# A change to a kernel

A Trainium2 kernel in Tile. Each change is traced through the code before it is run; then its result is given, and at the end why.

## The inputs

From the reference program:

~~~python
D_MODEL = 1024
BATCH = 1
SEQ = 256
DEPTH = 2
N_HEADS = 16
HEAD_DIM = 64
N_KV_HEADS = 4
ROT_DIM = HEAD_DIM // 4
ROPE_THETA = 500000.0
MOBA_BLOCK = 256
MOBA_TOPK = 3
MOBA_QCHUNK = 32
WINDOW = 128
D_FF = 2816
CONV_W = 3
N_A = DEPTH // 2
N_B = DEPTH - N_A
EPS = 1e-6
NEG = -1e30
DEPTH_2 = 1
CHUNK = 64
A_HEADS = 8
A_DK = 128
A_DV = 256
CONV_W_2 = 4
B_HEADS = 4
B_DK = 256
B_DV = 512
ROPE_BASE = 10000.0
D_FF_2 = 4 * D_MODEL
A_QK = A_HEADS * A_DK
A_V = A_HEADS * A_DV
B_QK = B_HEADS * B_DK
B_V = B_HEADS * B_DV
IN_SIZES = (A_QK, A_QK, A_V, A_V, A_HEADS, A_HEADS, B_QK, B_QK, B_V, B_V, D_MODEL, D_MODEL)
D_IN = sum(IN_SIZES)
_drawn_inputs = setup_inputs
def setup_inputs(seed=0):
    out = dict(first_inputs(seed))
    for name, value in second_inputs(seed + 1).items():
        if name != "x":
            out[name + "_2"] = value
    return out
def setup_inputs(seed=0):
    import zlib
    import numpy as np
    out = dict(_drawn_inputs(seed))
    spreads = {}
    factors = {'attn_norm': 8.0, 'kv_norm': 8.0, 'sinks_b': 46.691, 'ffn_norm': 2.977, 'conv_b': 5.948}
    for name, (base, spread) in spreads.items():
        noise = np.random.default_rng([zlib.crc32(name.encode()), seed]).standard_normal(out[name].shape)
        drawn = base * np.exp(spread * noise) if base else spread * noise
        out[name] = __import__('jax').numpy.asarray(drawn.astype(out[name].dtype))
    for name, factor in factors.items():
        out[name] = (out[name] * factor).astype(out[name].dtype)
    return out
~~~

## The kernel

This version passes the check below. Parts that the changes do not touch are left out, as marked.

~~~python
from contextlib import ExitStack
import numpy as np
import concourse.bass as bass
import concourse.tile as tile
from concourse import mybir
from concourse._compat import with_exitstack
F32 = mybir.dt.float32
F32R = mybir.dt.float32r
BF = mybir.dt.bfloat16
I32 = mybir.dt.int32
U8 = mybir.dt.uint8
AF = mybir.ActivationFunctionType
OP = mybir.AluOpType
def pause(n):
    for _ in range(n):
        yield
T = 256
D = 1024
EPS = 1e-6
LEVELS = 5
LA = 3
# ... lines 22 to 37 stand in the diff
       ("invf", 1), ("sgn", 1)]
CST = [("ident", 128), ("le", 128), ("gt", 128), ("decw", 4 * 256), ("cosb", 256), ("sinb", 256)]
def offsets(spec):
    out, o = {}, 0
    for n, w in spec:
        out[n] = (o, o + w)
        o += w
    return out, o
PRM_O, PRM_N = offsets(PRM)
CST_O, CST_N = offsets(CST)
PRM_A = PRM_O["cw0"][0]
CST_A = CST_O["decw"][0]
@with_exitstack
def body(ctx: ExitStack, tc: tile.TileContext, a):
    nc = tc.nc
    V, S, PE, G = nc.vector, nc.scalar, nc.tensor, nc.gpsimd
    ctx.enter_context(tc.manual_schedule())
    one = ctx.enter_context(tc.tile_pool(name="one", bufs=1))
    wk = ctx.enter_context(tc.tile_pool(name="wk", bufs=2))
    ps = ctx.enter_context(tc.tile_pool(name="ps", bufs=1, space=bass.MemoryType.PSUM))
    def T1(shape, dt=F32, name=None):
        return one.tile(shape, dt, name=name)
    def TW(shape, tag, bufs=2, dt=F32):
        return wk.tile(shape, dt, name=tag, tag=tag, bufs=bufs)
    side = {"n": 0, "dbusy": False}
    taken = {"w": [], "s": [], "d": []}
    BANKS = {"w": 2, "s": 2, "d": 4}
    def PT(tag="side"):
        if tag == "side":
            age = {t: taken[t][-BANKS[t]] if len(taken[t]) >= BANKS[t] else 0 for t in "sd"}
            tag = "s" if side["dbusy"] or deferred or age["s"] <= age["d"] else "d"
# ... lines 69 to 75 stand in the diff
    prm, cst = T1([128, PRM_N], name="prm"), T1([128, CST_N], name="cst")
    lvl = T1([128, LEVELS, 32], U8, "lvl")
    def P_(n, i=None):
        lo, hi = PRM_O[n]
        return prm[:, lo:hi] if i is None else prm[:, lo + i:lo + i + 1]
# ... lines 81 to 93 stand in the diff
    V.memset(mhalf, -0.5)
    half = T1([128, 2], name="half")
    V.memset(half, 0.5)
    EPS2 = T1([128, 2], name="EPS2")
    V.memset(EPS2, EPS)
    def bc(ap, n):
        return ap[:, None, :].to_broadcast([ap.shape[0], n, ap.shape[1]])
    def v2(t):
        return t.rearrange("p (a b) -> p a b", a=2)
    def mm(out, lhsT, rhs, start, stop):
        PE.matmul(out, lhsT, rhs, start=start, stop=stop, skip_group_check=True)
    def cp(eng, out, in_, scale=None):
        if eng == "S":
            S.activation(out, in_, AF.Copy, scale=scale) if scale is not None else S.copy(out, in_)
        elif scale is None:
            V.tensor_copy(out, in_)
        else:
            V.tensor_scalar(out, in_, scale, None, op0=OP.mult)
    def tr(out, in_):
        PE.transpose(out, in_, ident)
    chunks, pieces, halves = [], [], []
# ... lines 115 to 119 left out
    class Chunk:
        def __init__(self, src, cols, npieces, mm, pre=None, post=None):
            self.src, self.cols, self.np, self.mm = src, cols, npieces, mm
            self.pre, self.post = pre, post or {}
            self.bank = None
            self.g = min(2, npieces)
    def add(ck):
        ck.i = len(chunks)
        chunks.append(ck)
        return ck
    def order():
        for ck in chunks:
# ... lines 132 to 135 left out
        for i, (ck, s) in enumerate(pieces):
            last_of[where[ck.i, s]] = i
    def emit_dma(n):
        ck, s = halves[n]
# ... lines 140 to 142 left out
        nc.sync.dma_start(raws[n][:, :w], ck.src[:, c:c + w])
    def emit_hi(n):
        ck, s = halves[n]
        w = ck.cols // ck.np * ck.g
        hi = TW([128, 1024], "hi", LA + 1, F32R)
        S.activation(hi[:, :w], raws[n][:, :w], AF.Copy)
        parts[n] = [hi, w]
    def emit_lo(n, c):
        hi, w = parts[n][:2]
        if c == 0:
            parts[n].append(TW([128, 1024], "lo", LA + 1, F32R))
        lo = parts[n][2]
        c = slice(c, min(c + 512, w))
# ... lines 156 to 161 left out
    def load_w():
        emit_dma(state["dma"])
        state["dma"] += 1
    def ahead(i):
        while state["dma"] < len(halves) and state["dma"] < state["lo"] + RAW:
            load_w()
        done = False
        if state["lo"] < state["hi"]:
            state["part"] = emit_lo(state["lo"], state["part"])
            done = True
# ... lines 172 to 174 left out
        if state["hi"] < len(halves) and (state["hi"] < LA + 1 or last_of[state["hi"] - LA - 1] < i):
            emit_hi(state["hi"])
            state["hi"] += 1
            done = True
        return done
    def weights(i, ck, s):
# ... lines 181 to 183 left out
        hi, lo = parts[n][0], parts[n][-1]
        w = ck.cols // ck.np
        c = slice(s % ck.g * w, s % ck.g * w + w)
# ... lines 187 to 190 left out
    def start(gen):
        active.append(gen)
        return gen
    def step(gen):
        running.append(gen)
        try:
            next(gen)
        except StopIteration:
            active.remove(gen)
        running.pop()
    def others():
        for g in list(active):
            if g in active and g not in running:
                step(g)
    def drain(gen):
        while gen in active:
            step(gen)
# ... lines 208 to 216 left out
    zn = [0]
    def free(*tags):
        for t in tags:
            used[t] -= 1
    def wbank(more=0):
        if len(deferred) >= 4:
            drain(cur["stat"])
            late(1)
        wn[0] += 1
# ... lines 226 to 232 stand in the diff
        while deferred and n:
            deferred.pop(0)()
            n -= 1
    def wpost(post):
        def f(bank):
            if waiting():
                deferred.append(lambda: post(bank))
            else:
                late()
                post(bank)
        return f
# ... lines 244 to 246 left out
    def products(todo, xl_last=False):
        for j in (0, 2, 1) if xl_last else (0, 1, 2):
            for o, a0, a1, b0, b1, first, last in todo:
                mm(o, *((a0, b0), (a0, b1), (a1, b0))[j], first and j == 0, last and j == 2)
    def W_chunk(src, xs, post, pre=None, bank=None):
        def m(ck, s, hi, lo):
            xh, xl = xs
            if s == 0:
                ck.bank = PT(bank) if bank else wbank()
            todo = []
            for kk in range(2):
                k = 2 * s + kk
                for f in range(2):
                    c = slice(kk * 256 + f * 128, kk * 256 + f * 128 + 128)
                    todo.append((ck.bank[:, f * T:(f + 1) * T], hi[:, c], lo[:, c], xh[:, k], xl[:, k], k == 0 and f == 0, k == 7))
            products(todo, s == 0 and 0)
        return add(Chunk(src, 2048, 4, m, pre, {3: lambda ck: wpost(post)(ck.bank)}))
    def X_chunk(src, xs, post, pre=None):
        def m(ck, s, hi, lo):
            xh, xl = xs
            if s == 0:
                ck.bank = wbank()
            todo = []
            for kk in range(2):
                k = 2 * s + kk
                for t in range(2):
                    c = slice(kk * T, kk * T + T)
                    tt = slice(t * 128, t * 128 + 128)
                    todo.append((ck.bank[:, t * T:(t + 1) * T], xh[:, k, tt], xl[:, k, tt], hi[:, c], lo[:, c], k == 0 and t == 0, k == 7))
            products(todo, True)
        return add(Chunk(src, 2048, 4, m, pre, {3: lambda ck: wpost(post)(ck.bank)}))
    def N_chunk(src, xs, n, post):
        def m(ck, s, hi, lo):
            xh, xl = xs
            ck.bank = PT("d")
            o = ck.bank[:n, :T]
            for k in range(8):
                c = slice(k * n, k * n + n)
                mm(o, hi[:, c], xh[:, k], k == 0, False)
                mm(o, hi[:, c], xl[:, k], False, False)
                mm(o, lo[:, c], xh[:, k], False, k == 7)
        return add(Chunk(src, 8 * n, 1, m, None, {0: lambda ck: wpost(post)(ck.bank)}))
    class DGroup:
        pass
    def D_chunk(grp, src, c, n, ops, post=None, pre=None, done=None):
        def m(ck, s, hi, lo):
            if c == 0:
                if s == 0:
                    grp.banks = [None] * 4
                    side["dbusy"] = True
                grp.banks[s] = PT("d")
            todo = []
            for kk in range(2):
                for f in range(2):
                    w = slice(kk * 256 + f * 128, kk * 256 + f * 128 + 128)
                    todo.append((grp.banks[s][:, f * T:(f + 1) * T], hi[:, w], lo[:, w], *ops(2 * c + kk),
                                 c == 0 and kk == 0 and f == 0, c == n - 1 and kk == 1))
            products(todo)
        p = {}
        def dpost(s):
            if s == 3:
                side["dbusy"] = False
            post(s, grp.banks[s])
# ... lines 310 to 312 left out
        elif done is not None:
            p[3] = lambda ck: done(c)
        return add(Chunk(src, 2048, 4, m, pre, p))
    def D_tail(grp, src, n, ops, post, pre=None):
        for j in range(2):
            def m(ck, s, hi, lo, j=j):
                bank = grp.banks[2 * j + s // 2]
                todo = []
                for kk in range(2):
                    for f in range(2):
                        w = slice(kk * 256 + f * 128, kk * 256 + f * 128 + 128)
                        todo.append((bank[:, f * T:(f + 1) * T], hi[:, w], lo[:, w],
                                     *ops(2 * (n - 2) + 2 * (s % 2) + kk), False, s % 2 == 1 and kk == 1))
                products(todo)
            def dpost(b):
                if b == 3:
                    side["dbusy"] = False
                post(b, grp.banks[b])
            add(Chunk(src[j], 2048, 4, m, pre if j == 0 else None,
                      {1: lambda ck, j=j: dpost(2 * j), 3: lambda ck, j=j: dpost(2 * j + 1)}))
    def W_pair(src, xs, posts):
        xh, xl = xs
        banks = []
        def mk(j):
            def m(ck, s, hi, lo):
                k = 4 * j + s
                if k == 0:
                    banks.extend([wbank(), wbank(1)])
                todo = []
                for g in range(2):
                    for f in range(2):
                        c = slice(g * 256 + f * 128, g * 256 + f * 128 + 128)
                        todo.append((banks[g][:, f * T:(f + 1) * T], hi[:, c], lo[:, c], xh[:, k], xl[:, k],
                                     k == 0 and f == 0, k == 7))
                products(todo, k == 0)
            return m
        def done(ck):
            for g in range(2):
                wpost(posts[g])(banks[g])
        add(Chunk(src[0], 2048, 4, mk(0)))
        add(Chunk(src[1], 2048, 4, mk(1), None, {3: done}))
    def X_pair(src, xs, posts):
        xh, xl = xs
        banks = []
        def mk(j):
            def m(ck, s, hi, lo):
                k = 4 * j + s
                if k == 0:
                    banks.extend([wbank(), wbank(1)])
                todo = []
                for t in range(2):
                    tt = slice(t * 128, t * 128 + 128)
                    todo.append((banks[t], xh[:, k, tt], xl[:, k, tt], hi, lo, k == 0, k == 7))
                products(todo, True)
            return m
        def done(ck):
            for t in range(2):
# ... lines 370 to 375 stand in the diff
        S.activation(hi, xT[:, k], AF.Copy, scale=g)
        V.scalar_tensor_tensor(lo, xT[:, k], g, hi.bitcast(F32), op0=OP.mult, op1=OP.subtract)
    def split(src, hi, lo):
        S.activation(hi, src, AF.Copy)
        yield
        V.tensor_tensor(lo, src, hi.bitcast(F32), op=OP.subtract)
    class Norm:
        def __init__(self, tag="nacc"):
            self.acc, self.tag = None, tag
        def room(self, b):
            if b == 0:
                self.acc = TW([128, 512], self.tag, RING.get(self.tag, 1))
                return self.acc
            return TW([128, 512], "sq")
        def feed(self, b, sq):
            if b in (1, 2):
                V.tensor_tensor(self.acc, self.acc, sq, op=OP.add)
            if b == 2:
                V.tensor_tensor(self.acc[:, :T], self.acc[:, :T], self.acc[:, T:], op=OP.add)
            self.sq = sq
        def sums(self, out):
            sum_ch(out, [self.acc[:, :T], self.sq[:, :T], self.sq[:, T:]])
    def sum_ch(out, parts):
        for t in range(2):
            for j in range(0, 128, 32):
                for i, x in enumerate(parts):
                    c = t * 128 + j
                    mm(out[j:j + 32, t:t + 1], x[:, c:c + 32], ones, i == 0, i == len(parts) - 1)
    def square(src, sq=None):
        if sq is None:
            sq = TW([128, 512], "sq")
        S.activation(sq, src, AF.Square)
        return sq
    def rows(tok, n, bank):
        for t in range(n):
            tr(bank[:, t * 128:t * 128 + 128], tok[:, t:t + 1].to_broadcast([128, 128]))
    RB = T1([128, T], name="RB")
    RTOK = T1([128, 2], name="RTOK")
    def renorm():
# ... lines 415 to 418 left out
        for k in range(0, 8, 2):
            yield from pause(N_RN[k // 2])
            xn[k] = hold([128, 2, T], "qn")
            V.tensor_tensor(xn[k], TG[:, k:k + 2], bc(RB, 2), op=OP.mult)
            S.activation(XH[:, k:k + 2], xn[k], AF.Copy)
# ... lines 424 to 426 left out
    def stat(norm):
        ni[0] += 1
        n = ni[0]
        yield from pause(N_SY[n])
        p = PT("s")
        norm.sums(p)
        m = TW([128, 2], "tok2", 4)
        V.tensor_scalar(m, p[:, :2], 1.0 / D, EPS, op0=OP.mult, op1=OP.add)
        G.tensor_tensor(RTOK, m, mhalf[:, :2], op=OP.pow)
        yield from pause(N_STAT[n])
        p = PT("s")
        rows(RTOK, 2, p)
        S.copy(RB, p[:, :T])
    cur = {}
    ni = [0]
    CT, ST = T1([128, T], name="CT"), T1([128, T], name="ST")
    CR, SR = T1([128, T], name="CR"), T1([128, T], name="SR")
    def angles():
        posi, kq, pf, ang = SR.bitcast(I32), CR, CT, ST
        yield from pause(4)
# ... lines 447 to 451 left out
        V.tensor_scalar(ang, pf, P_("invf"), None, op0=OP.mult)
        yield from pause(4)
        V.tensor_scalar(kq, ang, float(np.float32(0.15915494309189535)), MAGIC, op0=OP.mult, op1=OP.add)
        V.tensor_scalar(kq, kq, MAGIC, None, op0=OP.subtract)
        yield from pause(4)
# ... lines 457 to 461 left out
        yield from pause(3)
        S.activation(CT, pf, AF.Sin)
        S.activation(ST, ang, AF.Sin)
        yield from pause(3)
        V.tensor_scalar(ST, ST, P_("sgn"), None, op0=OP.mult)
        masks2()
    def rope_rows():
        V.tensor_tensor(CR, CT, RB, op=OP.mult)
        V.tensor_tensor(SR, ST, RB, op=OP.mult)
    def rope(bank, out, C, S_):
        sw, t1 = TW([128, 512], "u"), TW([128, 512], "y")
        V.stream_shuffle(sw, bank, mask=SWAP)
        V.tensor_tensor(v2(t1), v2(bank), bc(C, 2), op=OP.mult)
        V.tensor_tensor(v2(sw), v2(sw), bc(S_, 2), op=OP.mult)
        V.tensor_tensor(out, v2(t1), v2(sw), op=OP.add)
    MF, MW = T1([128, 256], BF, "MF"), T1([128, 256], BF, "MW")
    identb = T1([128, 128], BF, "identb")
# ... lines 479 to 493 left out
    def attend(q, k, v, slot, window=False, sink=None, delay=0, done=False):
        yield from pause(delay + 1)
# ... lines 496 to 498 left out
        e = [TW([128, 384], "h", HB) for _ in range(2)]
        qbs = ((0, slice(0, 128), MW[:, 128:256]), (1, slice(128, 384), MW if window else MF))
        for h in range(2):
            r = slice(64 * h, 64 * h + 64)
            b = PT()
            mm(b[:, 0:128], q[r, 0:128], k[r, 0:128], True, False)
            mm(b[:, 128:384], q[r, 128:256], k[r, 0:256], True, False)
            for qb, c, m in qbs:
                i = 2 * h + qb
                V.tensor_tensor_reduce(e[h][:, c], b[:, c], m, 0.125, -3e38 if sink is None else P_("sinks", sink + h),
                                       op0=OP.add, op1=OP.max, accum_out=mx[:, i:i + 1])
        if done:
            free("qk")
        V.tensor_scalar(nm, mx, -1.0, None, op0=OP.mult)
        for h in range(2):
            for qb, c, _ in qbs:
                i = 2 * h + qb
                S.activation(e[h][:, c], e[h][:, c], AF.Exp, bias=nm[:, i:i + 1], accum_out=sums[:, i:i + 1])
        if sink is not None:
            es = TW([128, 4], "es", 4)
            for h in range(2):
                S.activation(es[:, 2 * h:2 * h + 2], nm[:, 2 * h:2 * h + 2], AF.Exp,
                             bias=P_("sinks", sink + h))
        yield from pause(2)
# ... lines 523 to 526 left out
        for h in range(2):
            for qb, c in ((0, slice(0, 128)), (1, slice(128, 384))):
                i = 2 * h + qb
                cp("V", e[h][:, c], e[h][:, c], ri[:, i:i + 1])
        yield from pause(1)
        pT = [TW([128, 384], "h", HB) for _ in range(2)]
        for h in range(2):
            b = PT()
            for i in range(3):
                tr(b[:, i * 128:i * 128 + 128], e[h][:, i * 128:i * 128 + 128])
            cp("S", pT[h], b[:, :384])
        yield from pause(1)
        b = PT()
        for h in range(2):
            o = slice(64 * h, 64 * h + 64)
            mm(b[o, 0:256], v(0, h), pT[h][:, 0:256], True, False)
            mm(b[o, 128:256], v(1, h), pT[h][:, 256:384], False, True)
        o = TW([128, T], "e")
        cp("S", o, b[:, :T])
        yield from split(o, *slots(slot))
    VA = REG[:, 0:2048].rearrange("p (t c) -> p t c", t=2)
    xs0 = (XH, XL)
# ... lines 549 to 573 stand in the diff
    def feed(b, *p, **kw):
        fed[b] = start(feed_x(b, *p, **kw))
        step(fed[b])
# ... lines 577 to 590 stand in the diff
            if j == 0:
                drain(cur["ang"])
                rope_rows()
            qk = hold([128, 2, T], "qk")
            rope(bank, qk, CR, SR)
            att[j] = start(attend(qk[:, 0], qk[:, 1],
# ... lines 597 to 607 stand in the diff
        if s == 3:
            start_stat(norm)
    def o_post(norm, gain):
        return lambda s, bank: resid(norm, s, bank, gain)
    def need(*js):
        def f():
            for j in js:
                while j not in att:
                    others()
                drain(att[j])
# ... lines 618 to 622 left out
    D_tail(g0, a["wo0t"], 4, slots, o_post(nf0, "g_ffn0"), need(4, 5, 6, 7))
    def evac(u, bank, raw):
        if raw:
            V.tensor_tensor(u, v2(bank), bc(RB, 2), op=OP.mult)
        else:
            cp("S", u, v2(bank))
    def tables():
        lvli = REG[:, 0:LEVELS * 32].bitcast(I32)
        nc.scalar.dma_start(lvli, a["lvl"])
        nc.scalar.dma_start(cst[:, CST_A:], a["cst"][:, CST_A:])
        def cast():
            yield from pause(40)
            V.tensor_copy(lvl.rearrange("p a b -> p (a b)"), lvli)
        start(cast())
    def ffn(l, dpost):
        cw, cb = "cw%d" % l, "cb%d" % l
        tasks = {}
        def act(j, bank):
# ... lines 641 to 643 left out
            for i in range(2):
                t = j + 22 * i
                S.activation(y[:, i], u[:, i], AF.Identity, bias=P_(cb, t), scale=P_(cw, 3 * t + 2))
            yield from pause(2)
            for s in (1, 2):
                for i in range(2):
                    V.scalar_tensor_tensor(y[:, i, s:], u[:, i, :T - s], P_(cw, 3 * (j + 22 * i) + 2 - s),
# ... lines 651 to 653 left out
            yield from pause(2)
# ... lines 655 to 657 left out
        def post(j):
            def f(bank):
                tasks[j] = start(act(j, bank))
                step(tasks[j])
            return f
        def pre(c):
            def f():
                drain(tasks[2 * c])
                drain(tasks[2 * c + 1])
# ... lines 667 to 670 left out
        W_pair(a["wu%dp" % l], xsR, [post(0), post(1)])
        if l == 0:
            chunks[-2].pre = tables
        for j in range(2, 22):
            W_chunk(a["wu%d" % l][j - 2], xsR, post(j))
# ... lines 676 to 682 left out
    def ffn0_post(s, bank):
        def second():
            yield from ()
            for k in range(8):
                split_gain(k, P_("g_kv", k), XH[:, k], XL[:, k])
        resid(n1, s, bank, "g_attn1")
        if s == 3:
            cur["kv"] = start(second())
    ffn(0, ffn0_post)
    KB, VB = [REG[:, 2048 + 512 * i:2560 + 512 * i].rearrange("p (a t) -> p a t", a=2) for i in range(2)]
    def k1_post(bank):
        rope(bank, KB, CR, SR)
    def v1_post(bank):
        for t in range(2):
            cp("V", VB[:, t], bank[:, t * T:t * T + T], RTOK[:, t:t + 1])
    def q1_task(c, bank):
        q = hold([128, 2, T], "qk")
        rope(bank, q, CR, SR)
# ... lines 701 to 709 left out
    def q1_post(c):
        def f(bank):
            if c == 0:
                rope_rows()
            step(start(q1_task(c, bank)))
        return f
    def kv1_post(bank):
        k1_post(bank)
        kready.append(1)
    W_pair(a["wq1p"], xsR, [q1_post(c) for c in range(2)])
    W_chunk(a["wk1"][0], xs0, kv1_post)
    X_chunk(a["wv1"][0], xs0, v1_post)
    for c in range(2, 4):
        W_chunk(a["wq1"][c - 2], xsR, q1_post(c))
# ... lines 724 to 727 left out
    D_tail(g1, a["wo1t"], 4, slots, o_post(nf1, "g_ffn1"), need(4, 5, 6, 7))
    GF = T1([128, 8], name="GF")
    na, nb = Norm(), Norm("y")
    RB1 = CR
    RT2 = T1([128, 4], name="RT2")
    RT1, RTM = RT2[:, 0:2], RT2[:, 2:4]
    def stat2():
        yield from pause(5)
        p = PT("s")
# ... lines 737 to 743 left out
        yield from pause(2)
        p = PT("s")
# ... lines 746 to 749 left out
        cur["renorm"] = start(renorm())
    def resid2(s, bank):
        if s == 0:
            V.tensor_tensor(GF, P_("g_fin"), P_("g_mixpre"), op=OP.mult)
        V.tensor_tensor(xT[:, 2 * s:2 * s + 2], xT[:, 2 * s:2 * s + 2], v2(bank), op=OP.add)
        feed(s, GF, xsR, na, nb, P_("g_fin"))
        if s == 3:
            cur["stat"] = start(stat2())
# ... lines 758 to 765 left out
            V.scalar_tensor_tensor(xT[:, k], xT[:, k], P_("g_fin", k), RB1, op0=OP.mult, op1=OP.mult)
# ... lines 767 to 785 left out
        V.tensor_scalar(e1, e1, 1.0, None, op0=OP.add)
# ... lines 787 to 790 left out
        V.tensor_scalar(u1, ax, 1.0, None, op0=OP.add)
        S.activation(sp, u1, AF.Ln)
        t1 = TW([128, 2, 8], "t1", 1)
        V.tensor_scalar(t1, u1, 1.0, None, op0=OP.subtract)
        V.tensor_tensor(ax, ax, t1, op=OP.subtract)
        V.reciprocal(t1, u1)
        V.tensor_tensor(ax, ax, t1, op=OP.mult)
        V.tensor_tensor(sp, sp, ax, op=OP.add)
        V.tensor_scalar(z, z, 0.0, None, op0=OP.max)
        V.tensor_tensor(sp, sp, z, op=OP.add)
        V.tensor_tensor(sp, sp, bc(ea, 2), op=OP.mult)
# ... lines 802 to 863 left out
    def delta_task(h, bank):
# ... lines 865 to 868 left out
        sq = TW([128, 512], "sq")[:, :T]
# ... lines 870 to 982 left out
        sq = square(p)
# ... lines 984 to 1002 left out
    def z_post(h):
        def f(bank):
            drain(cur["dec"])
            z = hold([128, 2, T], "zg")
            S.activation(z, v2(bank), AF.Silu)
            sz[h] = z
        return f
    def qka_post(h):
        def f(bank):
            delta[h] = start(delta_task(h, bank))
            step(delta[h])
        return f
    def va_post(h):
        def f(bank):
            step(start(v_task(h, bank)))
# ... lines 1018 to 1020 left out
        def f(bank):
            for c in range(2):
                if t == 0:
                    vbt[0, c] = hold([128, 2, 256], "v")
                cp("S", vbt[0, c][:, t], bank[:, c * 256:c * 256 + 256], RTM[:, t:t + 1])
# ... lines 1026 to 1038 left out
        def f(bank):
            if pre:
                pre()
            S.activation(dst[:, 2 * c:2 * c + 2], v2(bank), AF.Sigmoid)
# ... lines 1043 to 1045 left out
    def rotary(bank, out):
        A, B = TW([128, 2, T], "u"), TW([128, 2, T], "y")
# ... lines 1048 to 1081 left out
        V.tensor_tensor(sqs[0], sqs[0], sqs[1], op=OP.add)
# ... lines 1083 to 1101 left out
        def f(bank):
            o = hold([128, 2, T], "qn")
            rotary(bank, o)
            qkr[h, i] = o
            if h == 3 and i == 0:
                cur["x1"] = start(x1_task())
            if i == 1:
                ret[h] = start(ret_task(h))
        return f
    def vb_post(h, c):
        def f(bank):
            v = hold([128, 2, 256], "v")
            for t in range(2):
                cp("V", v[:, t], bank[:, t * T:t * T + T])
            vbt[h, c] = v
        return f
    def gb_post(h, c):
        def f(bank):
            z = hold([128, 2, T], "zg")
            S.activation(z, v2(bank), AF.Silu)
            szb.setdefault(h, []).append(z)
# ... lines 1123 to 1130 left out
    def da_chunk():
        c = da[0]
        da[0] += 1
        def pre():
            for h in (range(8) if c == 0 else (c,)):
                drain(delta[h])
        D_chunk(ga_, a["wbra"][c], c, 8, slots, da_post, pre, da_done)
    for h in range(4):
# ... lines 1139 to 1150 left out
        if h == 0:
            for c in range(4):
                W_chunk(a["wga"][c], xs0,
                        gate_post(GA, c, (lambda: [drain(delta[i]) for i in range(8)]) if c == 0 else None))
# ... lines 1155 to 1164 left out
    for c in range(8):
        D_chunk(gb_, a["wbrb"][c], c, 8, slots, db_post, (lambda h: lambda: drain(ret[h]))(c // 2))
# ... lines 1167 to 1173 left out
    def mix_post(s, bank):
        sq = square(bank, nmix.room(s))
        for i in range(2):
            cp("S", YG[:, 2 * s + i], bank[:, i * T:i * T + T], P_("g_mixpost", 2 * s + i))
        nmix.feed(s, sq)
        ygg[s] = hold([128, 2, 256], "v")
        for i in range(2):
            cp("V", ygg[s][:, i], YG[:, 2 * s + i], P_("g_mlppre", 2 * s + i))
        if s == 3:
            mix_fin()
    def x1g_task():
        for k in range(8):
            yield
            cp("S", X1G[:, k], xT[:, k], P_("g_mlppre", k))
    xtok, ytok = {}, {}
    def to_tok(src, s, banks):
        for t in range(2):
            for i in range(2):
                c = (2 * s + i) % 4 * 128
                tr(banks[t][:, c:c + 128], src[:, 2 * s + i, t * 128:t * 128 + 128])
    def x_tok(h):
        banks = [PT("s") for _ in range(2)]
        to_tok(xT, 2 * h, banks)
        to_tok(xT, 2 * h + 1, banks)
        for t in range(2):
            xtok[t, h] = hold([128, 2, T], "zg").rearrange("p a b -> p (a b)")
            cp("S", xtok[t, h], banks[t])
    def y_tok(h):
        banks = [PT("d") for _ in range(2)]
        to_tok(YG, 2 * h, banks)
        to_tok(YG, 2 * h + 1, banks)
        for t in range(2):
            ytok[t, h] = banks[t]
    def mix_fin():
        drain(cur["x1g"])
        side["dbusy"] = True
        y_tok(0)
        p = PT("s")
# ... lines 1212 to 1216 left out
        p = PT("s")
# ... lines 1218 to 1225 left out
        for k, n in ((0, 1), (1, 1), (2, 2), (4, 2), (6, 2)):
# ... lines 1227 to 1229 left out
            S.activation(XH[:, k:k + n], y, AF.Copy)
# ... lines 1231 to 1234 left out
        cur["res"] = start(res_task())
    GR = REG[:, 2048:3072]
    YO = REG[:, 0:2048].rearrange("p (t c) -> p t c", t=2)
    def res_task():
        yield from pause(3)
        nc.sync.dma_start(GR, a["gout"])
        sums = TW([128, 2, 2], "sums", 4)
        for h in range(2):
            for t in range(2):
                V.scalar_tensor_tensor(xtok[t, h], ytok[t, h], RM[:, t:t + 1], xtok[t, h], op0=OP.mult, op1=OP.add)
                S.activation(TW([128, 512], "sq"), xtok[t, h], AF.Square, accum_out=sums[:, h, t:t + 1])
        side["dbusy"] = False
        yield from pause(3)
        V.tensor_tensor(E1, sums[:, 0], sums[:, 1], op=OP.add)
        V.tensor_scalar(E1, E1, 1.0 / D, EPS, op0=OP.mult, op1=OP.add)
        V.scalar_tensor_tensor(E1, E1, EPS, E1, op0=OP.mult, op1=OP.mult)
    gw = DGroup()
    def wout_pre(c):
        def f():
            drain(mixes[c])
            if c == 0:
                drain(cur["x1"])
                cur["x1g"] = start(x1g_task())
            x_tok(c)
# ... lines 1259 to 1261 left out
    D_tail(gw, a["woutt"], 4, xslots, mix_post, lambda: [drain(mixes[c]) for c in (2, 3)])
    mtask = {}
    def m_act(j, bank):
# ... lines 1265 to 1268 left out
        s = slice((2 * j) % 16, (2 * j) % 16 + 2)
        yield from split(t, OH[:, s], OL[:, s])
    def m_post(j):
        def f(bank):
            mtask[j] = start(m_act(j, bank))
            step(mtask[j])
        return f
    yb = {}
    ysum = T1([128, 2, 2], name="ysum")
    tail = []
    def y_mm(k, h, ts, hi, lo):
        xh, xl = slots(k)
        todo = []
        for t in ts:
            tt = slice(t * 128, t * 128 + 128)
            todo.append((yb[t, h], xh[:, tt], xl[:, tt], hi, lo, k == 0, k == 31))
        products(todo, True)
    def y_post(t, h):
        S.activation(TW([128, 512], "sq"), yb[t, h], AF.Square, accum_out=ysum[:, t, h:h + 1])
        c = slice(512 * h, 512 * h + 512)
# ... lines 1289 to 1293 left out
        if h:
            for g in range(2):
                c = slice(512 * g, 512 * g + 512)
                n = 2 if t and g else 1
                for j in range(n):
                    cc = slice(c.start + j * 512 // n, c.start + (j + 1) * 512 // n)
                    V.scalar_tensor_tensor(YO[:, t, cc], YO[:, t, cc], tail_r[:, t:t + 1], xtok[t, g][:, cc.start - c.start:cc.stop - c.start], op0=OP.mult, op1=OP.add)
                    (nc.scalar if (g + j) % 2 else nc.sync).dma_start(a["out"][t, :, cc], YO[:, t, cc])
    tail_m, tail_r = T1([128, 2], name="tail_m"), T1([128, 2], name="tail_r")
    def m_down(c):
        def m(ck, s, hi, lo):
            k, h = 2 * c + s // 2, s % 2
            if k == 0:
                side["dbusy"] = True
                for t in range(2):
                    yb[t, h] = PT("d")
            if c < 14:
                y_mm(k, h, (0, 1), hi, lo)
                return
            y_mm(k, h, (0,), hi, lo)
            tail.append((k, h, hi, lo))
        def post(ck):
            drain(cur["res"])
            for h in range(2):
                y_post(0, h)
            for h in range(2):
                for k, g, hi, lo in tail:
                    if g == h:
                        y_mm(k, h, (1,), hi, lo)
                y_post(1, h)
        add(Chunk(a["wd2"][c], 2048, 4, m, lambda: [drain(mtask[c]), c or drain(cur["res"])], {3: post} if c == 15 else None))
    W_pair(a["wu2p"], xs0, [m_post(0), m_post(1)])
    for j in range(2, 16):
        W_chunk(a["wu2"][j - 2], xs0, m_post(j), None, "s" if j == 2 else None)
# ... lines 1328 to 1357 stand in the diff
        if s == 0 and ck.pre:
            ck.pre()
        hi, lo = weights(i, ck, s)
        ck.mm(ck, s, hi, lo)
        others()
        if s in ck.post:
            ck.post[s](ck)
        if deferred and not waiting():
            late()
# ... lines 1367 to 1370 left out
def pack(inp):
    f = np.float32
    def A(n):
        return np.asarray(inp[n])
    def wc(w, cols):
        return w[:, cols].reshape(8, 128, len(cols)).transpose(1, 0, 2).reshape(128, -1)
    def wset(w, collist):
        return np.ascontiguousarray(np.stack([wc(w, c) for c in collist]))
    def dset(w):
        n = w.shape[0] // 256
        return np.ascontiguousarray(
            w.reshape(n, 2, 128, 4, 256).transpose(0, 2, 3, 1, 4).reshape(n, 128, 2048))
    def pair(w, cols):
        return np.ascontiguousarray(w[:, cols].reshape(2, 4, 128, 512).transpose(0, 2, 1, 3).reshape(2, 128, 2048))
    def wsetp(name, w, collist):
        out[name + "p"] = pair(w, np.concatenate(collist[:2]))
        out[name] = wset(w, collist[2:])
    def dsett(name, w):
        out[name] = dset(w[:-512])
        out[name + "t"] = np.ascontiguousarray(
# ... lines 1391 to 1400 stand in the diff
    out["wk1"] = wset(w, [r(256)])
    out["wv1"] = wset(w, [256 + r(256)])
    hp = np.concatenate([np.concatenate([64 * h0 + r(64), 64 * h1 + r(64)]) for h0, h1 in QB_HEADS])
    w = A("w_q_b")[0]
    wsetp("wq1", w, [hp[256 * c:256 * c + 256] for c in range(4)])
    dsett("wo1", A("w_o_b")[0][hp])
    for l in range(2):
        w = A("w_up")[l]
        wsetp("wu%d" % l, w, [np.concatenate([128 * j + r(128), 2816 + 128 * j + r(128)]) for j in range(22)])
        dsett("wd%d" % l, A("w_down")[l])
    w = A("w_in_2")[0]
    q0, k0, v0, z0, b0 = 0, 1024, 2048, 4096, 6144
# ... lines 1413 to 1418 left out
    qka = [np.concatenate([q0 + 128 * h + r(128), k0 + 128 * h + r(128)]) for h in range(8)]
    va = [v0 + 256 * h + r(256) for h in range(8)]
    out["wqva"] = pair(w, np.concatenate([qka[0], va[0]]))
# ... lines 1422 to 1430 left out
    out["wbra"] = dset(A("w_br_a_2")[0])
    out["wbrb"] = dset(A("w_br_b_2")[0])
    dsett("wout", A("w_out_2")[0])
    wsetp("wu2", A("w_up_2")[0], [256 * j + r(256) for j in range(16)])
    out["wd2"] = np.ascontiguousarray(
        A("w_down_2")[0].reshape(16, 2, 128, D).transpose(0, 2, 1, 3).reshape(16, 128, 2048))
    out["gout"] = np.ascontiguousarray(np.broadcast_to(A("norm_mlp_post_2")[0][None], (128, D)))
    def vec(v):
        return v.reshape(-1, 128).T
    def row(v):
        return np.broadcast_to(v[None], (128, v.shape[0]))
    cw, cb, ca = A("conv_w"), A("conv_b"), A("conv_a_2")[0]
    d = r(128) % 64
    half = 8
    freq = (f(500000.0) ** (-(np.arange(0, 16, 2, dtype=f)) / f(16))).astype(f)
    invf = np.where(d < 16, freq[d % half], f(0)).astype(f)[:, None]
# ... lines 1447 to 1453 stand in the diff
        "cw0": cw[0].reshape(3, 44, 128).transpose(2, 1, 0).reshape(128, 132),
        "cw1": cw[1].reshape(3, 44, 128).transpose(2, 1, 0).reshape(128, 132),
        "cb0": vec(cb[0]), "cb1": vec(cb[1]),
        "conv_a": ca.reshape(4, 32, 128).transpose(2, 1, 0).reshape(128, 128),
        "norm_a": vec(A("norm_a_2")[0]), "norm_b": vec(A("norm_b_2")[0]),
        "a_log": row(A("a_log_2")[0]), "dt_bias": row(A("dt_bias_2")[0]),
        "sinks": row(sk[np.array([h for pr in QB_HEADS for h in pr])]),
        "invf": invf, "sgn": sgn,
    }
    out["prm"] = np.ascontiguousarray(np.concatenate([vals[n] for n, _ in PRM], axis=1))
# ... lines 1464 to 1467 left out
    J, I = r(256)[:, None], r(256)[None, :]
    ok = (J // 64) <= (I // 64)
    decw = []
    for h in range(4):
        m = np.where(ok, np.exp(lg[h] * np.abs(I - J)) / 16.0, 0.0).astype(f)
        decw.append(m[0:128])
    fb = (f(10000.0) ** (-(np.arange(0, 256, 2, dtype=f)) / f(256))).astype(f)
    ang = (np.arange(T, dtype=f)[None, :] * fb[:, None]).astype(f).astype(np.float64)
    cvals = {"ident": np.eye(128, dtype=f), "le": le, "gt": gt, "decw": np.concatenate(decw, axis=1),
             "cosb": np.cos(ang).astype(f), "sinb": np.sin(ang).astype(f)}
    out["cst"] = np.ascontiguousarray(np.concatenate([cvals[n] for n, _ in CST], axis=1))
# ... lines 1479 to 1481 left out
    for l in range(LEVELS):
        s = 1 << l
        m = ((i[:, None] // (2 * s)) == (j[None, :] // (2 * s))) & ((i[:, None] // s) % 2 == 1) & ((j[None, :] // s) % 2 == 0)
        lv[:, l] = m if l else np.concatenate([m[:32].T] * 4)
    out["lvl"] = lv.reshape(128, -1)
# ... lines 1487 to 1493 left out
def kernel(**inputs):
# ... lines 1495 to 1501 left out
    return y.reshape(1, T, D)
~~~

## The check

Each version is built for the chip and then run in the instruction-level simulator with its race detector on. The run must end, and the outputs must be finite and agree with the reference within bounds. A version can fail by a data race, a semaphore race, a deadlock, NaN or inf, wrong values, a read of memory that it has not written, or a refusal by the build. The simulator fills memory that was never written with NaN and refuses most reads of bytes that still belong to an earlier tile. Tile gives a tile its slot at its first write; tiles of one tag take their slots in the order in which the code first writes them, while other ready work may be reordered; a deadlock over slots is found when the kernel is built.

## Change 1, to the kernel above

~~~diff
--- before.py
+++ after.py
@@ -22,16 +22,17 @@
 HB = 6
 RAW = 4
 N_RN = (0, 1, 1, 5)
-N_SY = (0, 6, 4, 4, 3)
-N_STAT = (0, 3, 5, 2, 5)
+N_SY = (0, 1, 4, 4, 3)
+N_STAT = (0, 2, 5, 2, 5)
 N_AD0 = (4, 0, 0, 0, 0, 0, 0, 2)
 N_AD1 = (3, 2, 1, 3, 0, 0, 2, 0)
 N_CONV4 = (0, 1, 2, 2)
-N_M1 = (1, 1, 2, 3)
+WARM = 2
+X_FIRST = 4
 MAGIC = 12582912.0
 SWAP = list(range(8, 16)) + list(range(8)) + list(range(16, 32))
 QB_HEADS = [(p, 4 + p) for p in range(4)] + [(8 + p, 12 + p) for p in range(4)]
-PRM = [("g_attn0", 8), ("g_attn1", 8), ("g_kv", 8), ("g_ffn0", 8), ("g_ffn1", 8), ("g_fin", 8),
+PRM = [("g_attn1", 8), ("g_kv", 8), ("g_ffn0", 8), ("g_ffn1", 8), ("g_fin", 8),
        ("g_mixpre", 8), ("g_mixpost", 8), ("g_mlppre", 8),
        ("cw0", 132), ("cw1", 132), ("cb0", 44), ("cb1", 44), ("conv_a", 128),
        ("norm_a", 2), ("norm_b", 16), ("a_log", 8), ("dt_bias", 8), ("sinks", 16),
@@ -69,7 +70,8 @@
         side["n"] += 1
         taken[tag].append(side["n"])
         return ps.tile([128, 512], F32, name="ps_" + tag, tag=tag, bufs=BANKS[tag])
-    xT = T1([128, 8, T], name="xT")
+    xg = T1([128, 8 + 8 * T], name="xT")
+    xT = xg[:, 8:].rearrange("p (k t) -> p k t", k=8)
     XH, XL = T1([128, 8, T], F32R, "XH"), T1([128, 8, T], F32R, "XL")
     OH, OL = T1([128, 16, T], F32R, "OH"), T1([128, 16, T], F32R, "OL")
     REG = T1([128, 4096], name="REG")
@@ -81,13 +83,16 @@
     def C_(n):
         lo, hi = CST_O[n]
         return cst[:, lo:hi]
-    nc.scalar.dma_start(prm[:, :PRM_A], a["prm"][:, :PRM_A])
-    def load_x(b):
-        nc.sync.dma_start(xT[:, 2 * b:2 * b + 2], a["x"][:, 2 * b:2 * b + 2])
-    load_x(0)
+    def load_x(k, n):
+        c = slice(8 + k * T if k else 0, 8 + (k + n) * T)
+        nc.sync.dma_start(xg[:, c], a["x"][:, c])
+    load_x(0, 1)
     ident = C_("ident")
     ones = T1([128, 1], name="ones")
     V.memset(ones, 1.0)
+    idle = PT("s")
+    for _ in range(WARM):
+        PE.matmul(idle, ones.to_broadcast([128, 128]), ones.to_broadcast([128, 512]), start=True, stop=True, skip_group_check=True)
     warm = T1([128, 1], name="warm")
     S.copy(warm, ones)
     mhalf = T1([128, 16], name="mhalf")
@@ -226,7 +231,7 @@
         if len(deferred) + more >= 2 and wn[0] % 4 in (3, 0):
             return PT("d")
         return PT("w")
-    wn = [0]
+    wn = [1]
     def waiting():
         return cur["stat"] in active or cur.get("kv") in active
     def late(n=99):
@@ -370,6 +375,28 @@
                 wpost(posts[t])(banks[t])
         add(Chunk(src[0], 2048, 4, mk(0)))
         add(Chunk(src[1], 2048, 4, mk(1), None, {3: done}))
+    def X_quad(src, xs, posts):
+        xh, xl = xs
+        banks = {}
+        def mk(k0):
+            def m(ck, s, hi, lo):
+                k, g = k0 + s // 2, s % 2
+                todo = []
+                for t in range(2):
+                    if k == 0:
+                        banks[t, g] = PT("d" if g else "w")
+                    tt = slice(t * 128, t * 128 + 128)
+                    todo.append((banks[t, g], xh[:, k, tt], xl[:, k, tt], hi, lo, k == 0, k == 7))
+                products(todo, True)
+            return m
+        def done(ck):
+            drain(cur["stat"])
+            for g in range(2):
+                for t in range(2):
+                    wpost(posts[t, g])(banks[t, g])
+        first = add(Chunk(src[:, :1024], 1024, 2, mk(0)))
+        first.g = 1
+        add(Chunk(src[:, 1024:], 7168, 14, mk(1), None, {13: done}))
     def slots(t):
         return OH[:, t % 16], OL[:, t % 16]
     def split_gain(k, g, hi, lo):
@@ -549,25 +576,18 @@
     xsR = (OH[:, 8:16], OL[:, 8:16])
     TG = REG[:, 2048:4096].rearrange("p (k t) -> p k t", k=8)
     fed = {}
-    def feed_x(b, g, xs, norm, norm2=None, g2=None, first=False):
+    def feed_x(b, g, xs, norm, norm2=None, g2=None):
         s = slice(2 * b, 2 * b + 2)
         for k in (2 * b, 2 * b + 1):
-            cp("V" if first else "V", TG[:, k], xT[:, k], g[:, k:k + 1])
+            cp("V", TG[:, k], xT[:, k], g[:, k:k + 1])
         S.activation(xs[0][:, s], TG[:, s], AF.Copy)
-        if not first:
-            sq = square(xT[:, s], norm.room(b))
+        sq = square(xT[:, s], norm.room(b))
         if norm2:
             sq2 = norm2.room(b)
             for i in range(2):
                 S.activation(sq2[:, i * T:i * T + T], xT[:, 2 * b + i], AF.Square, scale=g2[:, 2 * b + i:2 * b + i + 1])
-        if first:
-            yield
-        else:
-            yield from pause(3)
+        yield from pause(3)
         V.tensor_tensor(xs[1][:, s], TG[:, s], xs[0][:, s].bitcast(F32), op=OP.subtract)
-        if first:
-            yield
-            sq = square(xT[:, s], norm.room(b))
         norm.feed(b, sq)
         if norm2:
             norm2.feed(b, sq2)
@@ -577,14 +597,21 @@
     def start_stat(norm):
         cur["stat"] = start(stat(norm))
     n0 = Norm()
-    def v0_pair(t):
-        return lambda bank: cp("S", VA[:, t, 0:512], bank, RTOK[:, t:t + 1])
-    def v0_post(c):
-        def f(bank):
-            for t in range(2):
-                S.activation(VA[:, t, c * 256:c * 256 + 256], bank[:, t * T:t * T + T], AF.Copy,
-                             scale=RTOK[:, t:t + 1])
-        return f
+    def feed_first():
+        def sq(b):
+            n0.feed(b, square(xT[:, 2 * b:2 * b + 2], n0.room(b)))
+        for k in range(X_FIRST, 8):
+            split_gain(k, xg[:, k:k + 1], xsR[0][:, k], xsR[1][:, k])
+            yield
+            if k % 2:
+                sq(k // 2 - 2)
+            yield
+        for b in range(2, 4):
+            sq(b)
+            yield
+        start_stat(n0)
+    def v0_post(t, g):
+        return lambda bank: cp("S", VA[:, t, 512 * g:512 * g + 512], bank, RTOK[:, t:t + 1])
     att = {}
     def qk0_post(j):
         def f(bank):
@@ -597,11 +624,9 @@
                                   lambda t, h: VA[:, t, j * 128 + h * 64:j * 128 + h * 64 + 64],
                                   j, delay=N_AD0[j], done=True))
         return f
-    X_pair(a["wv0p"], xsR, [v0_pair(t) for t in range(2)])
-    for c in range(2, 4):
-        X_chunk(a["wv0"][c - 2], xsR, v0_post(c))
+    X_quad(a["wv0"], xsR, {(t, g): v0_post(t, g) for t in range(2) for g in range(2)})
     for j in range(8):
-        W_chunk(a["wqk0"][j], xsR, qk0_post(j))
+        W_chunk(a["wqk0"][j], xsR, qk0_post(j), None, "d" if j == 0 else None)
     def resid(norm, s, bank, gain):
         V.tensor_tensor(xT[:, 2 * s:2 * s + 2], xT[:, 2 * s:2 * s + 2], v2(bank), op=OP.add)
         feed(s, P_(gain), xsR, norm)
@@ -1328,30 +1353,22 @@
         m_down(j - 2)
     for c in (14, 15):
         m_down(c)
-    chunks[0].g = 1
     order()
-    load_w()
-    load_w()
-    load_x(1)
-    load_w()
-    load_w()
-    load_x(2)
-    load_x(3)
-    nc.scalar.dma_start(cst[:, :CST_A], a["cst"][:, :CST_A])
-    nc.scalar.dma_start(SR.bitcast(I32), a["pos"])
-    def more(n):
-        for _ in range(n):
+    for k, n in ((1, 1), (2, 2), (4, 4)):
+        load_w()
+        if k == 1:
+            load_w()
+        load_x(k, n)
+    nc.sync.dma_start(prm[:, :PRM_A], a["prm"][:, :PRM_A])
+    nc.sync.dma_start(cst[:, :CST_A], a["cst"][:, :CST_A])
+    nc.sync.dma_start(SR.bitcast(I32), a["pos"])
+    for k in range(X_FIRST):
+        split_gain(k, xg[:, k:k + 1], xsR[0][:, k], xsR[1][:, k])
+        for _ in range(4 if k == 0 else 2):
             ahead(-1)
-    for b in range(4):
-        feed(b, P_("g_attn0"), xsR, n0, first=True)
-        more(1)
-        step(fed[b])
-        more(N_M1[b])
-        if b >= 1:
-            drain(fed[b - 1])
-    start_stat(n0)
     while ahead(-1):
         pass
+    cur["stat"] = start(feed_first())
     cur["ang"] = start(angles())
     nc.sync.dma_start(prm[:, PRM_A:], a["prm"][:, PRM_A:])
     for i, (ck, s) in enumerate(pieces):
@@ -1391,10 +1408,11 @@
             w[-512:].reshape(4, 128, 2, 2, 256).transpose(2, 1, 3, 0, 4).reshape(2, 128, 2048))
     r = np.arange
     out = {}
-    out["x"] = np.ascontiguousarray(A("x")[0].T.reshape(8, 128, T).transpose(1, 0, 2))
+    x = A("x")[0].T.reshape(8, 128, T).transpose(1, 0, 2).reshape(128, -1)
+    out["x"] = np.ascontiguousarray(np.concatenate([A("attn_norm")[0].reshape(8, 128).T, x], axis=1))
     out["pos"] = np.ascontiguousarray(np.broadcast_to(A("positions")[0].astype(np.int32)[None], (128, T)))
     w = A("w_qkv_a")[0]
-    wsetp("wv0", w, [2048 + 256 * c + r(256) for c in range(4)])
+    out["wv0"] = np.ascontiguousarray(w[:, 2048:].reshape(8, 128, 1024).transpose(1, 0, 2).reshape(128, -1))
     out["wqk0"] = wset(w, [np.concatenate([128 * j + r(128), 1024 + 128 * j + r(128)]) for j in range(8)])
     dsett("wo0", A("w_o_a")[0])
     w = A("w_kv_b")
@@ -1447,7 +1465,7 @@
     sgn = np.where(d < half, f(-1), f(1)).astype(f)[:, None]
     sk = A("sinks_b")[0]
     vals = {
-        "g_attn0": vec(A("attn_norm")[0]), "g_attn1": vec(A("attn_norm")[1]), "g_kv": vec(A("kv_norm")),
+        "g_attn1": vec(A("attn_norm")[1]), "g_kv": vec(A("kv_norm")),
         "g_ffn0": vec(A("ffn_norm")[0]), "g_ffn1": vec(A("ffn_norm")[1]), "g_fin": vec(A("final_norm")),
         "g_mixpre": vec(A("norm_mix_pre_2")[0]), "g_mixpost": vec(A("norm_mix_post_2")[0]),
         "g_mlppre": vec(A("norm_mlp_pre_2")[0]),
~~~

### Trace

1. The diff, hunk by hunk.
- Constants: `N_SY[1]` 6 to 1, `N_STAT[1]` 3 to 2; `N_M1` goes; `WARM`, `X_FIRST` are new; `g_attn0` leaves `PRM`, so every offset drops by 8.
- `xT` becomes a view of `xg` [128, 2056], whose columns 0..7 hold the gain.
- `load_x(k, n)` slices `xg` and `a["x"]`; the early `prm` load moves; `idle` takes one "s" bank for two matmuls.
- `wn` starts at 1.
- `X_quad`: two "w" and two "d" banks, chunks of 1024 and 7168 columns.
- `feed_x` loses `first`; `feed_first` and the new `v0_post` appear; `wqk0` j=0 takes a "d" bank.
- The startup is rewritten; x, prm, cst and pos loads go on sync.
- `pack`: gain placed before x; `wv0` is one 2-D array.

2. Is every byte of `xg` loaded? `load_x(0,1)` covers 0..263, (1,1) 264..519, (2,2) 520..1031, (4,4) 1032..2055. They are disjoint and end at 8 + 8*256. `pack` concatenates `attn_norm[0].reshape(8,128).T` with x as [128, 2048] in k, t order. Thus `xg[:, k:k+1]` is gain block k, and `xT[:, k]` is the old `xT[:, k]`. The gain arrives with the first load, which is traced before any `split_gain`.

3. `PRM` and `vals` both lose `g_attn0`; `np.concatenate` follows `PRM`, and `PRM_A` is recomputed. The printed user, `feed(b, P_("g_attn0"), ...)`, is removed. The first printed readers of the gains below `PRM_A` are `resid` and later; their load is traced before the piece loop. xT grows 32 bytes per partition and prm shrinks 32.

4. Is `idle` legal? `ones` is written by `V.memset` just before. Both operands are fp32 with a step-0 free dim, 128 and 512 columns. The Trainium skill's TensorE page allows a moving operand of 128x512 for every dtype, and 512 fp32 fill exactly one bank. `PT("s")` skips the `deferred` test, since that sits under `tag == "side"`. Both matmuls are on TensorE. Later "s" tiles are the two in `stat`; the second reuses idle's slot once those matmuls are done. Nobody reads `idle`, so its release waits on TensorE alone.

5. Does `X_quad` address the right weights? `wv0` is [128, 8*1024], column k*1024 + v. The first chunk has two pieces of 512: k=0, g=0 and 1. The second has 7168/14 = 512 per piece, s=0..13 giving k = 1 + s//2, g = s%2: s=0 is k=1,g=0; s=6 is k=4,g=0; s=13 is k=7,g=1. Those are columns 1024 + 512s, as required. Halves are 512 wide (`first.g = 1`), then 1024, which fits `hi` and `lo`. The code of `order` that cuts halves is partly left out; g=1 was also used there for chunk 0 before.

6. PSUM in `X_quad`: at k=0 g=0 two "w" tiles, g=1 two "d" tiles; `banks[t, g]` is reused afterwards. Each product has an output of [128, 512], `xh[:, k, tt]` or `xl[:, k, tt]` as lhsT and `hi` or `lo` as rhs. `first` is set only at k=0, j=0, and each group owns its whole bank, so no `first_mm` clears another group's bits. Stop falls before the last product in order (0, 2, 1); the PSUM page says `last_mm` has no observable effect.

7. Are `xsR` blocks written before the matmuls read them? Blocks 0..3 are split before the loop. `feed_first` takes one step after each piece. Step 1 (piece 0) splits k=4, step 3 k=5, step 5 k=6, step 7 (piece 6) k=7. Reads are at pieces 8, 10, 12 and 14. Every write is traced earlier, and Tile makes the matmul wait. `split_gain` writes `hi` on ScalarE and `lo` on VectorE from `hi.bitcast(F32)`; both take a [128,1] fp32 SBUF scalar.

8. Does the norm see all of x? Step 4 is sq(0) into `acc`, step 8 sq(1) added, step 9 sq(2) added and folded, step 10 sq(3) kept as `self.sq`. "sq" has two slots; the third tile takes the first's slot, whose reader, the add in `feed`, is already traced. `sums` reads acc's first half and both halves of sq(3): all eight blocks.

9. Question: can `done` use `RTOK` too early, since `cur["stat"]` is first `feed_first` and then `stat`? Step 11, after piece 10, ends `feed_first` through `start_stat`. `others` iterates a copy, so `stat` steps from piece 11: one pause, then at piece 12 the sums and `RTOK`, at 13 a pause, at 14 the rows and `RB`. After piece 15 `drain` is a no-op, `waiting()` is false, and four `post`s run at once. `RTOK` and `RB` are already written. If stat were still active, `drain` would first run it to its end, with no unwritten read.

10. Can slots deadlock? The four `X_quad` banks are read by posts traced before the next allocation. `wqk0` j=0 takes the third "d" tile at piece 16 and is read by its post at piece 19; no attention is active between. j=1 then takes "w" after `X_quad`'s reads. `D_chunk` takes four "d" tiles after those reads. Attention's `PT()` banks are each read in the generator step that allocates them, so the changed ages alter only which tag is chosen.

11. `wn`: before, 2 + 2 + 8 calls left it at 12; now 1 + 7 leaves it at 8. Both are 0 mod 4, so the later "d" choices keep their phase.

12. The sync queue: x0, w0, w1, x1, w2, x2-3, w3, x4-7, prm, cst, pos. `RAW = 4`, so these four raw tiles wait on no release. Later `load_w` runs only when `state["dma"] < state["lo"] + RAW`, after the old slot's readers are traced. ScalarE and VectorE waiting for x depend on loads already ahead in the queue. No cycle forms.

13. pos goes into `SR` before `angles` is first stepped; `invf` comes with `prm[:, PRM_A:]`, also traced before stepping. `drain(cur["ang"])` in `qk0_post(0)` still precedes `rope_rows`. cst's `ident` is loaded before `rows`.

14. Does anything miss the first `TG`? The removed path wrote TG and read it only to split x; `resid` refills it. `feed_x`'s remaining callers pass no `first`. V lands as `VA[:, t, 512g:512g+512]` times `RTOK` for its token block, matching the old layout and `attend`'s `j * 128 + h * 64`.

15. Weighing: no printed line leads to a fault. The riskiest new access is the read of `xsR` blocks 4..7 in the loop while a generator writes them; it is closed by one `others()` per piece, which puts k=7 at piece 6 against its read at piece 14. The next is `RTOK` in the posts, closed by `stat` ending at piece 14. The left-out parts of `order` and `weights` carry the remaining doubt. The forecast is a pass.

Verdict before the run: it passes the check (chance of passing: 88 in 100).

### Result

The version passed the check.

## Why change 1 passed

A near version deadlocked:

~~~text
DeadlockException: Deadlock detected!
Tile ps_w_1780 (needed by I-1781, InstMatmult from kernel.py::109) is waiting for a slot of tag 'w' of pool 'ps' (bufs=2); all of that tag's slots are held by ps_w_1622, ps_w_1623.
Tile raw_1874 (needed by I-1875, InstDMACopy from kernel.py::148) is waiting for a slot of tag 'raw' (without tag= or offset=, a tile's tag is its name) of pool 'wk' (bufs=4); all of that tag's slots are held by raw_1686, raw_1745, raw_1776, raw_1822.
If the tiles on a line above must be live at the same time, raise bufs= for their tag or give some of them another tag.
  line 1517, in kernel: build(nc, arrays)
  line 1510, in build: with tile.TileContext(nc) as tc:
~~~

From that version to this one:

~~~diff
--- before.py
+++ after.py
@@ -232,5 +232,5 @@
             return PT("d")
         return PT("w")
-    wn = [0]
+    wn = [1]
     def waiting():
         return cur["stat"] in active or cur.get("kv") in active
~~~

The easiest place to break is the bank choice in `wbank`, which goes by the running count: `if len(deferred) + more >= 2 and wn[0] % 4 in (3, 0):` returns a "d" bank, otherwise "w", and "w" has only two banks.

`X_quad` takes its banks by `PT` directly and `wqk0` j=0 names "d", so only seven `wbank` calls remain up to the end of `wqk0`, where the old code made twelve. With `wn = [1]` the count there is 8, again 0 mod 4. The next `W_pair` gets 9 and 10, both "w"; while the norm's `stat` is active, `wpost` defers both posts, and the next chunk gets 11, residue 3, with two posts deferred, hence "d".

With `wn = [0]` the pair gets 8 and 9, still both "w", but the next chunk gets 10, residue 2, and asks for a third "w". The message fits: `ps_w_1780` waits while consecutively named `ps_w_1622, ps_w_1623` hold both slots. Likely this is the `wu0p` pair; the message does not name it. The deferred readers come later, likely behind `stat`'s own matmuls on TensorE. The `raw_1874` line is likely the backlog: weight loads pile up behind the stuck matmul.

That two held slots cannot admit a third tile comes from the message; the phase comes from the code.

On a chip. No chip run of this version is shown, and a pass in the simulator leaves that open.

The trace in hindsight. The forecast was right. Step 11 decided it: "1 + 7 leaves it at 8. Both are 0 mod 4" recounts correctly, and it is the property the near version lacks. The trace stopped at the phase, though: step 10, on slots, did not follow a deferred `W_pair` holding both "w" banks, and step 15 ranked the `xsR` reads and `RTOK` above it. Steps 5 and 15 leaned on left-out parts of `order` and `weights`; the result settles those doubts for this check, and the left-out lines before the next pair did not upset the phase.

To carry over. When a change adds or removes calls to an allocator that picks a bank by a running count, recount the calls and follow the first later pair whose readers are deferred, checking which tag the next tile gets.
